# A change to a kernel

A Trainium2 kernel in raw Bass. Each change is traced through the code before it is run; then its result is given, and at the end why.

## The inputs

From the reference program:

~~~python
D_MODEL = 1024
BATCH = 1
SEQ = 1024
DEPTH = 1
DEC_BATCH = 8
DEC_SEQ = 4
PAST_LEN = 8192
PAGE_SIZE = 128
BRANCH_WIDTH = D_MODEL // 2
N_BRANCHES = 3
CONV_A_WIDTH = 31
CONV_A_GROUPS = 8
SGU_CHUNK = 128
SGU_HEADS = 8
CONV_C_WIDTH = 3
N_GROUPS = 4
EXPERTS_PER_GROUP = 8
N_EXPERTS = N_GROUPS * EXPERTS_PER_GROUP
TOP_K = 2
D_FF_EXPERT = D_MODEL // 2
MOE_BLOCK = 128
IN_COLS = 7 * BRANCH_WIDTH + N_BRANCHES * D_MODEL
EPS = 1e-6
kernel_name = "hybrid_conv_sgu_shortconv_hmoe_step"
_drawn_inputs = setup_inputs
def setup_inputs(seed: int = 0) -> dict:
    key = jax.random.key(seed)
    k = jax.random.split(key, 30)
    L, D, W, E, F = DEPTH, D_MODEL, BRANCH_WIDTH, N_EXPERTS, D_FF_EXPERT
    f32 = jnp.float32
    def nrm(i, shape, s):
        return jax.random.normal(k[i], shape, f32) * s
    return {
        "x_prompt": nrm(0, (BATCH, SEQ, D), 1.0),
        "x_sample": nrm(1, (DEC_BATCH, DEC_SEQ, D), 1.0),
        "c_prompt": nrm(2, (BATCH, D), 1.0),
        "c_sample": nrm(3, (DEC_BATCH, D), 1.0),
        "state_conv_a": nrm(4, (L, DEC_BATCH, CONV_A_WIDTH - 1, W), 0.5),
        "state_conv_c": nrm(5, (L, DEC_BATCH, CONV_C_WIDTH - 1, W), 1.0),
        "norm1_g": 1.0 + nrm(6, (L, D), 0.02),
        "norm2_g": 1.0 + nrm(7, (L, D), 0.02),
        "w_ada": nrm(8, (L, D, 6 * D), 0.3 * D ** -0.5),
        "b_ada": nrm(9, (L, 6 * D), 0.02),
        "w_in": nrm(10, (L, D, IN_COLS), D ** -0.5),
        "a_dw_w": nrm(11, (L, CONV_A_WIDTH, W), CONV_A_WIDTH ** -0.5),
        "a_dw_b": nrm(12, (L, W), 0.02),
        "a_norm_g": 1.0 + nrm(13, (L, W), 0.02),
        "a_norm_b": nrm(14, (L, W), 0.02),
        "b_norm_g": 1.0 + nrm(15, (L, W), 0.02),
        "b_norm_b": nrm(16, (L, W), 0.02),
        "b_spatial_w": nrm(17, (L, SGU_HEADS, SGU_CHUNK, SGU_CHUNK), SGU_CHUNK ** -0.5),
        "b_spatial_b": 1.0 + nrm(18, (L, SGU_HEADS, SGU_CHUNK), 0.02),
        "c_conv_w": nrm(19, (L, CONV_C_WIDTH, W), CONV_C_WIDTH ** -0.5),
        "w_branch": nrm(20, (L, N_BRANCHES, W, D), W ** -0.5),
        "w_out": nrm(21, (L, D, D), D ** -0.5),
        "w_router_g": nrm(22, (L, D, N_GROUPS), D ** -0.5),
        "b_router_g": nrm(23, (L, N_GROUPS), 0.01),
        "w_router_e": nrm(24, (L, D, E), D ** -0.5),
        "b_router_e": nrm(25, (L, E), 0.01),
        "w1": nrm(26, (L, E, D, F), D ** -0.5),
        "w3": nrm(27, (L, E, D, F), D ** -0.5),
        "w2": nrm(28, (L, E, F, D), F ** -0.5),
        "final_norm_g": 1.0 + nrm(29, (D,), 0.02),
    }
def setup_inputs(seed=0):
    import zlib
    import numpy as np
    out = dict(_drawn_inputs(seed))
    spreads = {}
    factors = {'norm2_g': 6.913,
     'a_dw_b': 8.0,
     'a_norm_g': 8.0,
     'a_norm_b': 8.0,
     'b_norm_g': 2.907,
     'b_norm_b': 2.8,
     'b_spatial_b': 8.0,
     'b_router_g': 8.0,
     'b_router_e': 8.0,
     'final_norm_g': 2.92}
    for name, (base, spread) in spreads.items():
        noise = np.random.default_rng([zlib.crc32(name.encode()), seed]).standard_normal(out[name].shape)
        drawn = base * np.exp(spread * noise) if base else spread * noise
        out[name] = __import__('jax').numpy.asarray(drawn.astype(out[name].dtype))
    for name, factor in factors.items():
        out[name] = (out[name] * factor).astype(out[name].dtype)
    return out
~~~

## The kernel

This version passes the check below. Parts that the changes do not touch are left out, as marked.

~~~python
import numpy as np
import concourse.bass as bass
from concourse import mybir
from contextlib import ExitStack
F32 = mybir.dt.float32
F32R = mybir.dt.float32r
BF16 = mybir.dt.bfloat16
I32 = mybir.dt.int32
U32 = mybir.dt.uint32
ALU = mybir.AluOpType
ACT = mybir.ActivationFunctionType
AX = mybir.AxisListType
P = 128
D = 1024
KD = D // P
W = D // 2
CW = W // P
SEQ, NS, TS = 1024, 8, 4
SMP = NS * TS
HALF = SEQ // 2
PT = HALF // P
TOK = SEQ + SMP
NT = 2 * PT + 1
KA, KC = 31, 3
HA, HC = KA - 1, KC - 1
# ... lines 26 to 29 left out
EPS = 1e-6
NB_A, NB_C, NB_B = 0, 2, 1
# ... lines 32 to 40 left out
GC0 = B0 + 2 * CW
GB0 = GC0 + 2 * KD
# ... lines 43 to 46 left out
AS, CS = HA + TS, HC + TS
NPAR = KA + KC + 3 + NS * HC
PAR_B, PAR_G, PAR_S, PAR_H = KA + KC, KA + KC + 1, KA + KC + 2, KA + KC + 3
# ... lines 50 to 53 left out
def build(nc, x_prompt, x_sample, c_prompt, c_sample, state_conv_a, state_conv_c, norm1_g, norm2_g,
# ... lines 55 to 59 left out
    with ctx:
        def sem(name):
            return ctx.enter_context(nc.semaphore(name))
# ... lines 63 to 74 left out
        def sb(name, shape, dt=F32):
            t, top[0] = at(name, shape, dt, top[0])
            return t
        TG = [HALF, HALF + SMP]
        TM = TG[1]
# ... lines 80 to 92 left out
        h_hi = sb("h_hi", [P, KD, TM], F32R)
        h_lo = sb("h_lo", [P, KD, TM], F32R)
# ... lines 95 to 99 left out
        act1_hi = sb("act1_hi", [P, CW, TM], F32R)
        act1_lo = sb("act1_lo", [P, CW, TM], F32R)
# ... lines 102 to 104 left out
        v_tok = sb("v_tok", [P, PT + 1, W])
# ... lines 106 to 110 left out
        a_in = sb("a_in", [P, CW, HA + HALF + NS * AS])
        conv = sb("conv", [P, CW, TM])
        xs = sb("xs", [P, 2, D])
        sig = sb("sig", [P, TM])
        chb = sb("chb", [P, TM])
        vT = sb("vT", [P, TM])
        g_at = top[0]
        gq = sb("gq", [P, TM])
        gt = sb("gt", [P, TM])
        htmp, _ = at("htmp", [P, KD, P], F32, g_at)
        ot = [sb(f"ot{s}", [P, TM]) for s in range(2)]
        p_in = sb("p_in", [P, HC + HALF + NS * CS])
        cv = sb("cv", [P, TM])
# ... lines 124 to 129 stand in the diff
        bn_g = sb("bn_g", [P, W])
        bn_b = sb("bn_b", [P, W])
        parT = sb("parT", [P, CW, NPAR])
        n1T = sb("n1T", [P, KD])
        modT = sb("modT", [P, 3 * KD, 9])
        blk64 = sb("blk64", [P, P])
        blk2 = sb("blk2", [P, 2])
# ... lines 137 to 144 stand in the diff
        ny = sb("ny", [P, NT])
        nt_ = sb("nt_", [P, NT])
        r2y = sb("r2y", [P, NT])
        rw = sb("rw", [P, KD, NR])
        rb = sb("rb", [P, NR])
# ... lines 150 to 156 left out
        junk, _ = at("junk", [P, D], F32, act0_at)
# ... lines 158 to 167 left out
        hist, o = at("hist", [HA * TS, 2, W], F32, o)
# ... lines 169 to 190 left out
        yin, _ = at("yin", [P, 2, 2, D], F32, h_at)
# ... lines 192 to 241 left out
        z_free = [sem(f"z_free{s}") for s in range(2)]
        whi_ok, wlo_ok = sem("whi_ok"), sem("wlo_ok")
        item_mm = sem("item_mm")
        x_sq, x_n = sem("x_sq"), sem("x_n")
        hhi_ok, hlo_ok = sem("hhi_ok"), sem("hlo_ok")
        chi_ok, clo_ok = sem("chi_ok"), sem("clo_ok")
# ... lines 248 to 254 stand in the diff
        ot_ok = sem("ot_ok")
        xres_in = sem("xres_in")
        x1_sq = sem("x1_sq")
        ab_in = sem("ab_in")
        h2_ok, h2_out, x1_out = sem("h2_ok"), sem("h2_out"), sem("x1_out")
        st_out = sem("st_out")
        block = ctx.enter_context(nc.Block())
        H2 = TM // 2
        def zv(s, g):
            return z[s][:, 0, 0:HALF] if g == 0 else z[s][:, :, 0:H2]
        def tv(ap, g):
            return ap[:, 0:HALF] if g == 0 else ap[:, 0:TM].rearrange("p (b t) -> p b t", b=2)
        def chunk(t, i):
            return t[:, i, :] if isinstance(i, int) else \
                t[:, bass.ds(i, 1), :].rearrange("p o t -> p (o t)")
# ... lines 270 to 276 left out
        def seqs(ap):
            return ap.rearrange("p (n t) -> p n t", n=NS)
# ... lines 279 to 282 left out
        def slot_use(g, u):
            return NI // 2 * g + u
# ... lines 285 to 287 left out
        def use(s, *name):
            QFILL[name], QUSE[name] = (s, qn[s]), (s, qf[s])
            qn[s] += 1
            qf[s] += name[0] != "ada"
# ... lines 292 to 298 left out
        for t in range(PT):
            use(t % 2, "xT", 0, t)
        for g in range(2):
            if g:
                for i in range(PT):
                    use(0, "h2T", 0, i), use(1, "lg", 0, i)
            else:
                use_ada(range(4, 12))
            for i in range(CW):
                use(0, "vT", g, i)
            for t in range(PT + g):
# ... lines 310 to 321 stand in the diff
            use(0, "oT", g, 0), use(1, "oT", g, 1)
            if g == 0:
                use(0, "xT", 1, PT)
            for n in range(2, KD):
                use(n % 2, "oT", g, n)
        for i in range(PT + 1):
            use(0, "h2T", 1, i), use(1, "lg", 1, i)
        use(0, "rank"), use(1, "cnt"), use(1, "pos"), use(1, "list")
        def q_wait_free(pe, *name, more=0):
            s, n = QUSE[name]
            if n:
                pe.wait_ge(q_free[s], n + more)
            return s
        def q_wait_ready(eng, *name, more=0):
            s, n = QFILL[name]
            eng.wait_ge(q_ready[s], n + 1 + more)
            return s
        def q_wait_read(eng, *name, more=0):
            s, n = QUSE[name]
            eng.wait_ge(q_free[s], n + 1 + more)
# ... lines 342 to 345 left out
        def tiles(g):
            return [(t, P) for t in range(PT)] + ([(PT, SMP)] if g else [])
# ... lines 348 to 350 left out
        XT = [(g, t, rows) for g in range(2) for t, rows in tiles(g)]
        XN = {(g, t): n for n, (g, t, _) in enumerate(XT)}
        XUSE = {(g, t): sum(1 for gg, tt, _ in XT[:n] if tt % 2 == t % 2) for n, (g, t, _) in enumerate(XT)}
# ... lines 354 to 368 left out
        def dense_done(eng):
# ... lines 370 to 373 left out
            q_wait_read(eng, "lg", 1, PT)
# ... lines 375 to 660 left out
        def moe_vector(dve):
            def tt(out, a, b, op):
                return dve.tensor_tensor(out, a, b, op)
            def rsqrt(y, v, t):
                dve.drain()
                dve.tensor_scalar(y.bitcast(I32), v.bitcast(I32), 1, None, ALU.logical_shift_right)
                dve.drain()
                dve.tensor_scalar(y.bitcast(I32), y.bitcast(I32), -1, MAGIC, ALU.mult, ALU.add)
                for _ in range(3):
                    dve.drain()
                    tt(t, y, y, ALU.mult)
                    dve.drain()
                    dve.scalar_tensor_tensor(t, v, -0.5, t, ALU.mult, ALU.mult)
                    dve.drain()
                    last = dve.scalar_tensor_tensor(y, t, 1.5, y, ALU.add, ALU.mult)
                return last
# ... lines 677 to 827 left out
        def _(sp):
# ... lines 829 to 874 left out
        def _(pool):
            def x_load(g, t):
                s, rows = t % 2, dict(tiles(g))[t]
                if XUSE[g, t]:
                    gl, tl, _ = [k for k in XT if k[1] % 2 == s][XUSE[g, t] - 1]
                    q_wait_ready(pool, "xT", gl, tl)
                pool.dma_start(xs[0:rows, s, :], x_rows(g, t)).then_inc(x_in[s], 16)
# ... lines 882 to 898 left out
            pool.memset(a_in[:, :, 0:HA], 0.0).then_inc(consts, 1)
# ... lines 900 to 941 left out
            for j in range(12):
                pool.wait_ge(modr_ok, j + 1)
                pool.dma_start(mod_dram[:, j * 512:(j + 1) * 512], modr[:, j % 2, :]).then_inc(mod_out[j % 2], 16)
                if j == 3:
# ... lines 946 to 949 left out
                    for n in range(NS):
                        pool.dma_start(wsS[n * TS:(n + 1) * TS, :, n * TS:(n + 1) * TS],
                                       wsT[0:TS, :, 0:TS]).then_inc(bd_in, 16)
            def tail_out(g, t, rows):
                r0 = t * P + g * PT * P
                pool.dma_start(x1_dram[bass.ds(r0, rows), :], chunk(xres, t)[0:rows, :]).then_inc(x1_out, 16)
# ... lines 956 to 962 stand in the diff
                    pool.dma_start(new_a_sample[0, :, 0:HA - TS, :], state_conv_a[0, :, TS:HA, :]).then_inc(st_out, 16)
                    q_wait_read(pool, "stA")
                    q_wait_read(pool, "stC")
                    pool.dma_start(new_a_prompt[0, 0], xs[0:HA, 0, 0:W]).then_inc(st_out, 16)
                    pool.dma_start(new_c_prompt[0, 0], xs[0:HC, 1, 0:W]).then_inc(st_out, 16)
                    for n in range(NS):
                        pool.dma_start(new_a_sample[0, n, HA - TS:HA, :], xs[n * TS:(n + 1) * TS, 0, W:D]).then_inc(st_out, 16)
                        pool.dma_start(new_c_sample[0, n], xs[n * TS + TS - HC:(n + 1) * TS, 1, W:D]).then_inc(st_out, 16)
                    pool.wait_ge(v_out, 16)
                pool.wait_ge(blo_ok, CW * (g + 1))
                for t, rows in tiles(g):
# ... lines 974 to 982 left out
                q_wait_read(pool, "oT", g, KD - 1)
# ... lines 984 to 988 left out
            for off, buf in ((3, B2), (4, A2)):
                for n in range(NS):
                    pool.dma_start(buf[n * TS:(n + 1) * TS, :],
                                   mod_dram[1 + n:2 + n, off * D:(off + 1) * D].to_broadcast([TS, D])).then_inc(ab_in, 16)
# ... lines 993 to 995 left out
        def _(act):
            act.dma_start(crow[0:1, :], c_prompt).then_inc(c_in, 16)
            act.dma_start(crow[1:9, :], c_sample).then_inc(c_in, 16)
            def par(dst, src):
# ... lines 1000 to 1021 left out
            def x_square(g, t):
# ... lines 1023 to 1026 left out
                if n:
                    act.wait_ge(x_sq, n)
                act.activation(conv_flat[0:rows, 0:D], xs[0:rows, t % 2, :], ACT.Square,
                               accum_out=ssq[0:rows, n:n + 1]).then_inc(x_sq, 1)
            def h_round(g, t):
                rows = dict(tiles(g))[t]
                q_wait_read(act, "xT", g, t)
                if g and t == 0:
                    act.wait_ge(item_mm, item_no(0, O0 // 2, 0))
                act.activation(h_hi[:, :, t * P:t * P + rows], htmp[:, :, 0:rows], ACT.Copy).then_inc(hhi_ok, 1)
            def w_round(g, u, s, kn=KD):
                act.wait_ge(w_in_sem[s], slot_use(g, u) * 16 + 16)
# ... lines 1039 to 1043 left out
            s = q_wait_ready(act, "par")
            act.activation(parT[:], q[s][:, 0, 0:CW * 64].rearrange("p (c n) -> p c n", n=64)[:, :, 0:NPAR],
                           ACT.Copy).then_inc(q_free[s], 1)
            s = q_wait_ready(act, "n1")
            act.activation(n1T[:], q[s][:, 0, 0:KD], ACT.Copy).then_inc(q_free[s], 1)
            s = q_wait_ready(act, "hist")
# ... lines 1050 to 1054 left out
            s = q_wait_ready(act, "ws")
            act.activation(wsT[:], q[s][:, :, :].rearrange("p b (h t) -> p (b h) t", t=P), ACT.Copy).then_inc(q_free[s], 1)
            q_wait_read(act, "par")
            q_wait_read(act, "ws")
            act.activation(p_hist[:], parT[:, :, PAR_H:NPAR], ACT.Copy).then_inc(aux_ok, 1)
# ... lines 1060 to 1065 left out
            def tail_squares(g):
                q_wait_read(act, "oT", g, KD - 1)
                if g:
                    q_wait_read(act, "lg", 0, PT - 1)
# ... lines 1070 to 1074 left out
            def tail_tile(g, t, rows=P):
                s = q_wait_ready(act, "h2T", g, 0, more=t)
                act.activation(h2T[:, :, 0:rows], q[s][:, :, :].rearrange("p b (k t) -> p (b k) t", t=P)[:, :, 0:rows],
                               ACT.Copy).then_inc(q_free[s], 1)
            for g in range(2):
                T = TG[g]
                def a_chunk(i):
                    act.wait_ge(item_mm, item_no(g, i, 0) + 1)
                    if g or first(i):
                        act.wait_ge(z_free[1], slot_use(g, i))
                    act.activation(tv(sig, g), zv(0, g), ACT.Sigmoid).then_inc(z_free[0], 1)
# ... lines 1086 to 1094 left out
                def c_chunk(i, u, s0):
                    for k in range(3):
                        uk, s = u + (s0 + k) // 2, (s0 + k) % 2
                        if k == 0:
                            act.wait_ge(item_mm, item_no(g, uk, s) + 1)
                            act.activation(tv(chb, g), zv(s, g), ACT.Copy).then_inc(z_free[s], 1)
                        w_round(g, uk + 1, s)
                        if k == 2:
                            act.wait_ge(z_free[s], slot_use(g, uk) + 1)
                            act.activation(chunk(act0_hi, i)[:, 0:T], cv[:, 0:T], ACT.Copy).then_inc(chi_ok, 1)
                if g == 0:
                    q_wait_ready(act, "ada", 11)
# ... lines 1107 to 1111 left out
                def b_item(i, s):
# ... lines 1113 to 1115 left out
                    act.wait_ge(z_free[1 - s], slot_use(g, u) + s)
# ... lines 1117 to 1119 left out
                def b_chunk(i, kn=KD):
                    b_item(i, 0)
                    w_round(g, i + (B0 // 2 + 1), 0)
                    b_item(i, 1)
                    w_round(g, i + (B0 // 2 + 1), 1, kn)
                    s = q_wait_ready(act, "vT", g, 0, more=i)
                    if g:
                        act.activation(v_tok[0:SMP, PT, bass.ds(i * P, P)], q[s][0:SMP, 1, 0:P], ACT.Copy)
                    act.activation(v_tok[:, 0:PT, bass.ds(i * P, P)],
                                   q[s][:, 0, :].rearrange("p (t c) -> p t c", c=P), ACT.Copy).then_inc(q_free[s], 1)
# ... lines 1130 to 1134 left out
                def gate(n0, i, k0=KD, k1=CW):
                    u = i + n0 // 2
                    act.wait_ge(item_mm, item_no(g, u, 0) + 1)
                    act.wait_ge(z_free[1], slot_use(g, u))
                    act.activation(tv(sig, g), zv(0, g), ACT.Sigmoid).then_inc(z_free[0], 1)
                    if k0:
                        w_round(g, u + 1, 0, k0)
                        w_round(g, u + 1, 1, k1)
                with act.Fori(0, KD) as i:
                    gate(GC0, i)
                if g == 0:
                    for s in range(2):
                        act.wait_ge(mod_out[s], 16 * 6)
                else:
                    act.wait_ge(h2_out, 16 * PT)
                    q_wait_read(act, "lg", 0, PT - 1)
                act.wait_ge(bb_ok, PT + g * (PT + 1))
# ... lines 1152 to 1157 stand in the diff
                        act.activation(xs[0:SMP, k, W:D], q[s][0:SMP, 1, :], ACT.Copy).then_inc(q_free[s], 1)
                def squares(cs):
                    for c in cs:
                        q_wait_read(act, "mu", g, c)
                        act.activation(a_in[:, c, 0:T], conv[:, c, 0:T], ACT.Square).then_inc(asq_ok, 1)
                def silus(cs):
                    for c in cs:
                        n = CW * g + c
                        q_wait_read(act, "bc", g, c)
                        if n:
                            act.wait_ge(af_ok, n)
                        gain, shift = parT[:, c, PAR_G:PAR_G + 1], parT[:, c, PAR_S:PAR_S + 1]
                        act.activation(gq[:, 0:T], conv[:, c, 0:T], ACT.Sigmoid, bias=shift, scale=gain)
# ... lines 1171 to 1184 stand in the diff
                    act.wait_ge(alo_ok, CW)
                    x_square(1, 0)
                    x_square(1, 1)
                gate(GA0, KD - 1, None)
                def out_item(j, s, ready=None):
                    u = j + O0 // 2
                    act.wait_ge(item_mm, item_no(g, u, s) + 1)
                    if first(j) or g:
                        if isinstance(j, int):
                            q_wait_ready(act, "oT", g if j else 0, 2 * j - 2 + s if j else KD - 2 + s)
                        else:
                            q_wait_ready(act, "oT", g, 2 + s, more=j - 2)
# ... lines 1197 to 1201 left out
                    last.then_inc(ot_ok if g else z_free[s], 1)
# ... lines 1203 to 1228 left out
        def _(dve):
            def tt(out, a, b, op):
                return dve.tensor_tensor(out, a, b, op)
            def rsqrt(y, v, t):
                dve.drain()
                dve.tensor_scalar(y.bitcast(I32), v.bitcast(I32), 1, None, ALU.logical_shift_right)
                dve.drain()
                dve.tensor_scalar(y.bitcast(I32), y.bitcast(I32), -1, MAGIC, ALU.mult, ALU.add)
                for _ in range(3):
                    dve.drain()
                    tt(t, y, y, ALU.mult)
                    dve.drain()
                    dve.scalar_tensor_tensor(t, v, -0.5, t, ALU.mult, ALU.mult)
                    dve.drain()
                    last = dve.scalar_tensor_tensor(y, t, 1.5, y, ALU.add, ALU.mult)
                return last
            def w_low(g, u, s, kn=KD):
                dve.wait_ge(whi_ok, split_no(g, u, s) + 1)
                tt(w_lo[s][:, 0:kn, :], w_raw[s][:, 0:kn, :], w_hi[s][:, 0:kn, :].bitcast(F32),
                   ALU.subtract).then_inc(wlo_ok, 1)
            def x_norm(g, t):
                n, rows = XN[g, t], dict(tiles(g))[t]
                dve.wait_ge(x_sq, n + 1)
# ... lines 1252 to 1257 left out
            def x_mod(g, t):
                rows = dict(tiles(g))[t]
                dve.drain()
                s = q_wait_ready(dve, "xT", g, t)
# ... lines 1262 to 1278 left out
                tt(h_lo[:, :, t * P:t * P + rows], htmp[:, :, 0:rows],
                   h_hi[:, :, t * P:t * P + rows].bitcast(F32), ALU.subtract).then_inc(hlo_ok, 1)
# ... lines 1281 to 1315 left out
            def conv_taps(g, c, k, first_tap=False):
                src = chunk(a_in, c)
                wt = parT[:, c, k:k + 1] if isinstance(k, int) else parT[:, c, bass.ds(k, 1)]
                parts = [(conv[:, c, 0:HALF], src[:, bass.ds(k, HALF)])]
                if g:
                    parts.append((seqs(conv[:, c, HALF:TM]),
                                  src[:, HA + HALF:].rearrange("p (n t) -> p n t", t=AS)[:, :, bass.ds(k, TS)]))
                dve.drain()
                for out, x in parts:
                    if first_tap:
                        last = dve.tensor_scalar(out, x, wt, parT[:, c, PAR_B:PAR_B + 1], ALU.mult, ALU.add)
                    else:
                        last = dve.scalar_tensor_tensor(out, x, wt, out, ALU.mult, ALU.add)
                return last
# ... lines 1330 to 1338 left out
            def tail_logits(g, t, rows=P):
# ... lines 1340 to 1342 left out
                tt(dst, q[s][0:rows, 0, 0:NR], rb[0:rows, :], ALU.add).then_inc(q_free[s], 1)
            def tail_start(g):
                nt = PT + g
# ... lines 1346 to 1351 left out
            for g in range(2):
                T = TG[g]
                def a_chunk(i):
                    w_low(g, i + 1, 0)
                    s = 1
                    dve.wait_ge(z_free[0], slot_use(g, i) + 1)
# ... lines 1358 to 1363 left out
                    last.then_inc(z_free[1], 1)
# ... lines 1365 to 1370 left out
                if g == 0:
                    dve.wait_ge(consts, N_CONST)
                    q_wait_read(dve, "hist")
# ... lines 1374 to 1389 left out
                def c_chunk(i, u, s0, taps):
# ... lines 1391 to 1398 left out
                    dve.wait_ge(z_free[sh], slot_use(g, uh) + 1)
# ... lines 1400 to 1404 left out
                    last.then_inc(z_free[sc], 1)
# ... lines 1406 to 1411 left out
                    for k in range(KC):
                        dve.drain()
                        wt = parT[:, i, KA + k:KA + k + 1] if isinstance(i, int) else \
                            parT[:, bass.ds(i, 1), KA + k:KA + k + 1].rearrange("p a b -> p (a b)")
                        parts = [(cv[:, 0:HALF], p_in[:, k:k + HALF])]
# ... lines 1417 to 1419 left out
                        for out, x in parts:
                            if k == 0:
                                dve.tensor_scalar(out, x, wt, None, ALU.mult)
                            else:
                                dve.scalar_tensor_tensor(out, x, wt, out, ALU.mult, ALU.add)
                    for k in taps[len(taps) // 2:]:
                        conv_taps(g, 0, k)
                    dve.drain()
                    dve.wait_ge(item_mm, item_no(g, ub, sb_) + 1)
                    tt(tv(cv, g), zv(sb_, g), tv(cv, g), ALU.mult).then_inc(z_free[sb_], 1)
                    w_low(g, ub + 1, sb_)
                    n = i + CW * g
                    dve.wait_ge(chi_ok, n + 1)
                    tt(chunk(act0_lo, i)[:, 0:T], cv[:, 0:T], chunk(act0_hi, i)[:, 0:T].bitcast(F32),
                       ALU.subtract).then_inc(clo_ok, 1)
                conv_taps(g, 0, 0, True)
# ... lines 1436 to 1442 stand in the diff
                    dve.wait_ge(gq_ok, n + 1)
                    dve.tensor_scalar(gt[:, 0:T], gq[:, 0:T], GELU1, GELU0, ALU.mult, ALU.add)
                    dve.drain()
                    tt(tv(gt, g), tv(gt, g), zv(s, g), ALU.mult).then_inc(gt_ok, 1)
                    dst = vT
                    if s == 0:
                        if first(i):
                            q_wait_ready(dve, "vT", g, 0, more=i - 1)
                        out = tv(vT, g)
                    else:
                        out = tv(chunk(u_sb, i), g)
                    dve.wait_ge(gs_ok, n + 1)
                    tt(out, tv(gq, g), zv(s, g), ALU.mult).then_inc(z_free[s], 1)
# ... lines 1456 to 1474 stand in the diff
                        w_low(g, u + 1, 0, k0)
                    dve.wait_ge(z_free[0], slot_use(g, u) + 1)
                    dve.wait_ge(item_mm, item_no(g, u, 1) + 1)
                    m = chunk(macc, i)
                    if b == NB_C:
                        tt(tv(m, g), zv(1, g), tv(sig, g), ALU.mult).then_inc(z_free[1], 1)
                    else:
                        tt(tv(chb, g), zv(1, g), tv(sig, g), ALU.mult).then_inc(z_free[1], 1)
                        dve.drain()
                        last = tt(m[:, 0:T], m[:, 0:T], chb[:, 0:T], ALU.add)
                        if b == NB_A:
# ... lines 1486 to 1505 stand in the diff
                    src = q[s][:, 0, 0:CW * rows].rearrange("p (c t) -> p c t", t=rows)
                    ut = u_sb[:, :, t * P:t * P + rows]
                    dve.drain()
                    if rows == P:
                        tt(tmp, src, s_bias[:], ALU.add).then_inc(q_free[s], 1)
                    else:
                        for c in range(CW):
                            last = tt(seqs(tmp[:, c, :]), seqs(src[:, c, :]),
                                      s_bias[:, c:c + 1, 0:TS].to_broadcast([P, NS, TS]), ALU.add)
# ... lines 1515 to 1535 stand in the diff
                if g:
                    spatial(PT, SMP)
                for c in range(CW):
                    dve.wait_ge(bhi_ok, CW * g + c + 1)
                    tt(act1_lo[:, c, 0:T], u_sb[:, c, 0:T], act1_hi[:, c, 0:T].bitcast(F32), ALU.subtract).then_inc(blo_ok, 1)
                def parts_of(c, s):
                    p = [(conv[:, c, 0:HALF], q[s][:, 0, :])]
                    return p + [(conv[:, c, HALF:TM], q[s][:, 1, 0:SMP])] if g else p
                def centre(cs):
                    for c in cs:
                        s = q_wait_ready(dve, "mu", g, c)
                        for x, m in parts_of(c, s):
                            last = tt(x, x, m, ALU.subtract)
# ... lines 1549 to 1555 stand in the diff
                        last = dve.tensor_scalar(rs_v[0:rows, cc, t, :], src[0:rows, cc, t, :], EPS, None, ALU.add)
                    last.then_inc(q_free[s], 1)
                    a, b, c = (x[:, cc, :, :].rearrange("p c t j -> p (c t j)") for x in (rs_y, rs_v, rs_t))
                    rsqrt(a, b, c).then_inc(rs_ok, 1)
                def normed(c):
                    s = q_wait_ready(dve, "bc", g, c)
# ... lines 1562 to 1564 left out
                def silus(cs):
                    normed(cs[0])
                    for c in cs:
                        n = CW * g + c
                        if c + 1 in cs:
                            normed(c + 1)
                        dve.wait_ge(ay_ok, n + 1)
# ... lines 1572 to 1594 stand in the diff
                    x_norm(1, 0)
                    x_norm(1, 1)
                gated(NB_A, GA0, KD - 1, None)
                def out_smp(j, s):
                    if not g:
# ... lines 1600 to 1603 left out
                    tt(seqs(ot[s][:, HALF:TM]), seqs(zsample(s)), g1.unsqueeze(2).to_broadcast([P, NS, TS]),
                       ALU.mult).then_inc(z_free[s], 1)
                def out_add(j, s):
                    if isinstance(j, int):
                        q_wait_ready(dve, "oT", g, 2 * j + s)
                    else:
                        q_wait_ready(dve, "oT", g, 2 + s, more=j - 1)
# ... lines 1611 to 1615 left out
                    tt(x, q[s][:, 0, :].rearrange("p (t c) -> p t c", c=P), x, ALU.add).then_inc(q_free[s], 1)
# ... lines 1617 to 1656 left out
        def _(pe):
# ... lines 1658 to 1666 left out
            s = q_wait_free(pe, "hist")
# ... lines 1668 to 1672 left out
            s = q_wait_free(pe, "ws")
# ... lines 1674 to 1676 left out
            s = q_wait_free(pe, "sic")
# ... lines 1678 to 1681 left out
            q_wait_read(pe, "sic")
# ... lines 1683 to 1706 left out
            def item(g, u, s, hi, lo, kn=KD):
                pe.wait_ge(wlo_ok, split_no(g, u, s) + 1)
                if g or first(u):
                    pe.wait_ge(z_free[s], slot_use(g, u))
                for b, t0, t1 in halves(g):
                    for k in range(kn):
                        out = z[s][:, b, 0:t1 - t0]
                        pe.matmul(out, w_hi[s][:, k, :], hi[:, k, t0:t1], start=(k == 0), stop=False)
                        pe.matmul(out, w_hi[s][:, k, :], lo[:, k, t0:t1], start=False, stop=False)
                        last = pe.matmul(out, w_lo[s][:, k, :], hi[:, k, t0:t1], start=False, stop=(k == kn - 1))
                last.then_inc(item_mm, 1)
# ... lines 1718 to 1724 left out
            def logits(g, t, rows=P):
                q_wait_read(pe, "h2T", g, 0, more=t)
# ... lines 1727 to 1731 left out
            for g in range(2):
                T = TG[g]
                pe.wait_ge(hlo_ok, PT + g * (PT + 1))
# ... lines 1735 to 1747 left out
                if g == 0:
                    for j in range(4, 12):
                        if j == 4:
                            q_wait_free(pe, "ada", 4)
# ... lines 1752 to 1756 left out
                def v_chunk(i):
# ... lines 1758 to 1761 left out
                    pe.wait_ge(z_free[0], slot_use(g, i + B0 // 2) + 1)
# ... lines 1763 to 1767 left out
                def pairs(n0, lo, hi_, xh, xl):
                    if hi_ == lo + 1:
                        item(g, lo + n0 // 2, 0, h_hi, h_lo)
                        item(g, lo + n0 // 2, 1, xh, xl, CW)
                        return
                    with pe.Fori(lo, hi_) as i:
                        item(g, i + n0 // 2, 0, h_hi, h_lo)
                        item(g, i + n0 // 2, 1, xh, xl, CW)
                pe.wait_ge(clo_ok, CW * (g + 1))
                pairs(GC0, 0, PT, act0_hi, act0_lo)
                def spatial(t, rows=P):
                    s = q_wait_free(pe, "sp", g, t)
                    pe.wait_ge(vn_ok, PT + g * (PT + 1))
                    if t == PT:
                        pe.wait_ge(bd_in, 16 * NS)
                    for h in range(HEADS):
                        ws = wsT[:, h, :] if t < PT else wsS[:, h, :]
                        last = pe.matmul(q[s][64 * (h % 2):64 * (h % 2) + 64, 0, (h // 2) * rows:(h // 2 + 1) * rows],
                                         v_tok[0:rows, t, 64 * h:64 * h + 64], ws, start=True, stop=True)
                    last.then_inc(q_ready[s], 1)
                spatial(0)
                for i in range(PT, KD):
                    if i - PT + 1 < PT:
                        spatial(i - PT + 1)
                    elif g:
                        spatial(PT, SMP)
                    pairs(GC0, i, i + 1, act0_hi, act0_lo)
                if g:
                    for name, src, n in (("stA", a_tail, HA), ("stC", p_tail, HC)):
                        s = q_wait_free(pe, name)
                        for c in range(CW):
# ... lines 1799 to 1842 stand in the diff
                pairs(GA0, 1, KD, act0_hi, act0_lo)
                def out_item(j, s):
                    u = j + O0 // 2
                    pe.wait_ge(w_in_sem[s], slot_use(g, u) * 16 + 16)
                    pe.wait_ge(z_free[s], slot_use(g, u))
# ... lines 1848 to 1852 left out
                def out_transpose(j, s):
                    if isinstance(j, int):
                        q_wait_free(pe, "oT", g, 2 * j + s)
                    else:
                        pe.wait_ge(q_free[s], QUSE["oT", g, 2 + s][1] + (j - 1))
                    pe.wait_ge(z_free[s], slot_use(g, j + O0 // 2) + 1)
# ... lines 1859 to 1892 left out
def kernel(**inputs):
# ... lines 1894 to 1897 left out
    for name in _INS:
        a = np.ascontiguousarray(inputs[name])
        arrays[f"in_{name}_dram"] = a
        args.append(nc.dram_tensor(f"in_{name}_dram", a.shape, mybir.dt.from_np(a.dtype), kind="ExternalInput").ap())
    for i, shape in enumerate(_OUTS):
        args.append(nc.dram_tensor(f"out_{i}_dram", shape, F32, kind="ExternalOutput").ap())
# ... lines 1904 to 1906 left out
~~~

## The check

Each version is built for the chip and then run in the instruction-level simulator with its race detector on. The run must end, and the outputs must be finite and agree with the reference within bounds. A version can fail by a data race, a semaphore race, a deadlock, NaN or inf, wrong values, a read of memory that it has not written, or a refusal by the build. The simulator fills memory that was never written with NaN and refuses most reads of bytes that still belong to an earlier tile.

## Change 1, to the kernel above

~~~diff
--- before.py
+++ after.py
@@ -124,6 +124,7 @@
         a_tail = sb("a_tail", [P, CW, HA + SMP])
         p_tail = sb("p_tail", [P, CW, HC + SMP])
         p_hist = sb("p_hist", [P, CW, NS * HC])
+        tap_s = sb("tap_s", [P, 2, 2, SMP])
         wsT = sb("wsT", [P, HEADS, P])
         wsS = sb("wsS", [SMP, HEADS, SMP])
         s_bias = sb("s_bias", [P, CW, P])
@@ -137,8 +138,8 @@
         rs_v = sb("rs_v", [P, CW, PT + 1, 2])
         rs_y = sb("rs_y", [P, CW, PT + 1, 2])
         rs_t = sb("rs_t", [P, CW, PT + 1, 2])
-        bn6 = sb("bn6", [P, 6])
-        mv = sb("mv", [P, 2])
+        bn6 = sb("bn6", [P, PT + 1, 6])
+        mv = sb("mv", [P, PT + 1, 2])
         ssq = sb("ssq", [P, NT])
         ssq2 = sb("ssq2", [P, NT])
         nv = sb("nv", [P, NT])
@@ -248,7 +249,7 @@
         gt_ok, gs_ok, gq_ok = sem("gt_ok"), sem("gs_ok"), sem("gq_ok")
         vT_ok, vn_ok, v_out = sem("vT_ok"), sem("vn_ok"), sem("v_out")
         bb_ok, bhi_ok, blo_ok = sem("bb_ok"), sem("bhi_ok"), sem("blo_ok")
-        cnv_ok = sem("cnv_ok")
+        cnv_ok, cnvp_ok = sem("cnv_ok"), sem("cnvp_ok")
         asq_ok, rs_ok, ay_ok, af_ok, ahi_ok, alo_ok = (
             sem(n) for n in ("asq_ok", "rs_ok", "ay_ok", "af_ok", "ahi_ok", "alo_ok"))
         macc_ok = sem("macc_ok")
@@ -310,12 +311,11 @@
                 use(t % 2, "sp", g, t)
             if g:
                 use(0, "stA"), use(1, "stC")
-            for c in range(3):
+            for c in range(CW):
                 use(c % 2, "mu", g, c)
-            use(1, "var", g, 0)
-            for c in range(3):
+            use(1, "var", g)
+            for c in range(CW):
                 use(c % 2, "bc", g, c)
-            use(0, "mu", g, 3), use(1, "var", g, 3), use(0, "bc", g, 3)
             if g == 0:
                 for t in range(PT):
                     use(t % 2, "xT", 1, t)
@@ -956,7 +956,43 @@
                 n_ = before_wait(pool, PT * g + t + 1)
                 pool.wait_ge(h2_ok, n_)
                 pool.dma_start(h2_dram[bass.ds(r0, rows), :], h2s[0:rows, :]).then_inc(h2_out, 16)
+            def conv_taps(g):
+                q_wait_read(pool, "par")
+                q_wait_read(pool, "hist")
+                pool.wait_ge(z_free[1], slot_use(g, CW - 1) + 1)
+                pool.wait_ge(x_sq, (PT, 2 * PT + 1)[g])
+                if g:
+                    pool.wait_ge(alo_ok, CW)
+                pool.wait_ge(hlo_ok, (PT, 2 * PT + 1)[g])
+                samples = a_in[:, 2:4, HA + HALF:].rearrange("p c (n t) -> p c n t", t=AS)
+                def product(k):
+                    for c in range(2):
+                        wt, bias = parT[:, 2 + c, k:k + 1], parT[:, 2 + c, PAR_B:PAR_B + 1]
+                        parts = [(a_in[:, 2 + c, k:k + HALF], conv[:, 2 + c, 0:HALF] if k == 0 else
+                                  xs[:, k % 2, c * HALF:(c + 1) * HALF])]
+                        if g:
+                            parts.append((samples[:, c, :, k:k + TS], seqs(conv[:, 2 + c, HALF:TM]) if k == 0 else
+                                          seqs(tap_s[:, k % 2, c, :])))
+                        for x, out in parts:
+                            if k == 0:
+                                pool.tensor_scalar(out, x, wt, bias, ALU.mult, ALU.add)
+                            else:
+                                pool.tensor_scalar(out, x, wt, None, ALU.mult)
+                product(0)
+                product(1)
+                for k in range(1, KA):
+                    pool.drain()
+                    if k + 1 < KA:
+                        product(k + 1)
+                    if g:
+                        sums = conv[:, 2:4, HALF:TM]
+                        pool.tensor_tensor(sums, tap_s[:, k % 2, :, :], sums, ALU.add)
+                    sums = conv[:, 2:4, 0:HALF]
+                    last = pool.tensor_tensor(sums, xs[:, k % 2, :].rearrange("p (c t) -> p c t", c=2), sums, ALU.add)
+                last.then_inc(cnvp_ok, 1)
+                pool.drain()
             for g in range(2):
+                conv_taps(g)
                 if g == 1:
                     pool.wait_ge(vn_ok, 2 * PT + 1)
                     pool.dma_start(new_v_sample[0].rearrange("n t c -> (n t) c"), v_tok[0:SMP, PT, :]).then_inc(v_out, 16)
@@ -1152,6 +1188,7 @@
                 for c in range(CW):
                     act.activation(act1_hi[:, c, 0:T], u_sb[:, c, 0:T], ACT.Copy).then_inc(bhi_ok, 1)
                 if g:
+                    act.wait_ge(cnvp_ok, 2)
                     for k, rows in ((0, HA), (1, HC)):
                         s = q_wait_ready(act, ("stA", "stC")[k])
                         act.activation(xs[0:rows, k, 0:W], q[s][0:rows, 0, :], ACT.Copy)
@@ -1171,14 +1208,13 @@
                         act.activation(gt[:, 0:T], conv[:, c, 0:T], ACT.Identity, bias=shift, scale=gain).then_inc(ay_ok, 1)
                         act.wait_ge(af_ok, n + 1)
                         act.activation(act0_hi[:, c, 0:T], conv[:, c, 0:T], ACT.Copy).then_inc(ahi_ok, 1)
-                squares(range(3))
+                squares(range(CW))
                 gate(GB0, 0)
-                silus(range(3))
-                with act.Fori(1, KD - 1) as i:
+                silus([0, 1])
+                gate(GB0, 1)
+                silus([2, 3])
+                with act.Fori(2, KD) as i:
                     gate(GB0, i)
-                squares([3])
-                gate(GB0, KD - 1)
-                silus([3])
                 with act.Fori(0, KD - 1) as i:
                     gate(GA0, i)
                 if g == 0:
@@ -1436,7 +1472,6 @@
                 with dve.Fori(0, CW // 2) as i:
                     c_chunk(i * 2, i * 3 + C0 // 2, 0, [i * 15 + (1 + k) for k in range(8)])
                     c_chunk(i * 2 + 1, i * 3 + (C0 // 2 + 1), 1, [i * 15 + (9 + k) for k in range(7)])
-                cnv = [CW * g]
                 def b_item(i, s):
                     n = i * 2 + (2 * CW * g + s)
                     u = i + B0 // 2
@@ -1456,19 +1491,19 @@
                 def b_chunk(i, taps, kn=KD):
                     b_item(i, 0)
                     w_low(g, i + (B0 // 2 + 1), 0)
-                    for k in taps[:4]:
+                    for k in taps[:1]:
                         conv_taps(g, 1, k)
                     b_item(i, 1)
                     w_low(g, i + (B0 // 2 + 1), 1, kn)
-                    for k in taps[4:]:
+                    for k in taps[1:]:
                         conv_taps(g, 1, k)
                 if g:
                     dve.wait_ge(x1_out, 16 * PT)
                 conv_taps(g, 1, 0, True)
-                b_chunk(0, range(1, 9))
+                b_chunk(0, range(1, 3))
                 with dve.Fori(1, CW - 1) as i:
-                    b_chunk(i, [i * 8 + (k + 1) for k in range(8)])
-                b_chunk(CW - 1, range(25, 31), CW)
+                    b_chunk(i, [i * 2 + (k + 1) for k in range(2)])
+                b_chunk(CW - 1, range(7, 9), CW)
                 def gated(b, n0, i, k0=KD, k1=CW):
                     u = i + n0 // 2
                     if k0:
@@ -1486,20 +1521,27 @@
                             last.then_inc(macc_ok, 1)
                     if k0:
                         w_low(g, u + 1, 1, k1)
-                def v_norm(t, rows=P):
-                    v = chunk(v_tok, t)[0:rows, :]
-                    dve.bn_stats(bn6[0:rows, :], v)
+                def v_stats():
+                    nt = PT + g
+                    for t, rows in tiles(g):
+                        dve.bn_stats(bn6[0:rows, t, :], v_tok[0:rows, t, :])
                     dve.drain()
-                    dve.bn_aggr(mv[0:rows, :], bn6[0:rows, :])
+                    for t, rows in tiles(g):
+                        dve.bn_aggr(mv[0:rows, t, :], bn6[0:rows, t, :])
                     dve.drain()
-                    dve.tensor_scalar(nv[0:rows, 0:1], mv[0:rows, 1:2], EPS, None, ALU.add)
-                    rsqrt(ny[0:rows, 0:1], nv[0:rows, 0:1], nt_[0:rows, 0:1])
+                    dve.tensor_scalar(nv[:, 0:nt], mv[:, 0:nt, 1:2].rearrange("p t o -> p (t o)"), EPS, None, ALU.add)
+                    rsqrt(ny[:, 0:nt], nv[:, 0:nt], nt_[:, 0:nt])
+                def v_norm(ts):
+                    vs = [(t, r, v_tok[0:r, t, :]) for t, r in tiles(g) if t in ts]
                     dve.drain()
-                    dve.tensor_scalar(v, v, mv[0:rows, 0:1], ny[0:rows, 0:1], ALU.subtract, ALU.mult)
+                    for t, r, v in vs:
+                        dve.tensor_scalar(v, v, mv[0:r, t, 0:1], ny[0:r, t:t + 1], ALU.subtract, ALU.mult)
                     dve.drain()
-                    tt(v, v, bn_g[0:rows, :], ALU.mult)
+                    for t, r, v in vs:
+                        tt(v, v, bn_g[0:r, :], ALU.mult)
                     dve.drain()
-                    tt(v, v, bn_b[0:rows, :], ALU.add).then_inc(vn_ok, 1)
+                    for t, r, v in vs:
+                        tt(v, v, bn_b[0:r, :], ALU.add).then_inc(vn_ok, 1)
                 def spatial(t, rows=P):
                     s = q_wait_ready(dve, "sp", g, t)
                     tmp = gt[:, 0:CW * rows].rearrange("p (c t) -> p c t", t=rows)
@@ -1515,21 +1557,21 @@
                         last.then_inc(q_free[s], 1)
                     dve.drain()
                     tt(ut, tmp, ut, ALU.mult).then_inc(bb_ok, 1)
-                conv_taps(g, 2, 0, True)
                 q_wait_read(dve, "vT", g, CW - 1)
-                if g:
-                    v_norm(PT, SMP)
-                with dve.Fori(0, PT) as i:
+                k = 9
+                for i in range(KD):
                     gated(NB_C, GC0, i)
-                    v_norm(i)
-                    for k in range(3):
-                        conv_taps(g, 2, i * 3 + (1 + k))
-                k = 1 + 3 * PT
-                for i in range(PT, KD):
-                    gated(NB_C, GC0, i)
-                    spatial(i - PT)
-                    for _ in range(4 if i < KD - 2 else 5):
-                        last = conv_taps(g, 2, k)
+                    if i == 0:
+                        v_stats()
+                    elif i < 3:
+                        v_norm((2 * i - 2, 2 * i - 1))
+                    elif i == 3:
+                        if g:
+                            v_norm((PT,))
+                    else:
+                        spatial(i - PT)
+                    for _ in range((2, 2, 2, 4, 3, 3, 3, 3)[i]):
+                        last = conv_taps(g, 1, k)
                         k += 1
                 assert k == KA
                 last.then_inc(cnv_ok, 1)
@@ -1549,7 +1591,7 @@
                         last.then_inc(q_free[s], 1)
                 def inverse(cs):
                     c0, n = cs[0], len(cs)
-                    s = q_wait_ready(dve, "var", g, c0)
+                    s = q_wait_ready(dve, "var", g)
                     src = q[s][:, 0, 0:CW * (PT + 1) * 2].rearrange("p (c t j) -> p c t j", c=CW, j=2)
                     cc = slice(c0, c0 + n)
                     for t, rows in tiles(g):
@@ -1572,23 +1614,14 @@
                         tt(conv[:, c, 0:T], gq[:, 0:T], gt[:, 0:T], ALU.mult).then_inc(af_ok, 1)
                         dve.wait_ge(ahi_ok, n + 1)
                         tt(act0_lo[:, c, 0:T], conv[:, c, 0:T], act0_hi[:, c, 0:T].bitcast(F32), ALU.subtract).then_inc(alo_ok, 1)
-                centre(range(3))
-                conv_taps(g, 3, 0, True)
+                centre(range(CW))
                 gated(NB_B, GB0, 0)
-                inverse(range(3))
-                silus(range(3))
-                with dve.Fori(1, KD - 2) as i:
+                inverse(range(CW))
+                silus([0, 1])
+                gated(NB_B, GB0, 1)
+                silus([2, 3])
+                with dve.Fori(2, KD) as i:
                     gated(NB_B, GB0, i)
-                    for k in range(5):
-                        conv_taps(g, 3, i * 5 + (k - 4))
-                gated(NB_B, GB0, KD - 2)
-                for k in range(26, 31):
-                    last = conv_taps(g, 3, k)
-                last.then_inc(cnv_ok, 1)
-                centre([3])
-                gated(NB_B, GB0, KD - 1)
-                inverse([3])
-                silus([3])
                 with dve.Fori(0, KD - 1) as i:
                     gated(NB_A, GA0, i)
                 if g == 0:
@@ -1799,44 +1832,42 @@
                             transposed(q[s][0:n, 0, c * P:(c + 1) * P], src[:, c, 0:n])
                             last = transposed(q[s][0:SMP, 1, c * P:(c + 1) * P], src[:, c, n:n + SMP])
                         last.then_inc(q_ready[s], 1)
-                def mean(c, n_cnv):
+                def mean(c):
                     s = q_wait_free(pe, "mu", g, c)
-                    pe.wait_ge(cnv_ok, n_cnv)
+                    pe.wait_ge(cnv_ok if c < 2 else cnvp_ok, g + 1)
                     last = pe.matmul(q[s][:, 0, :], blk64[:], conv[:, c, 0:HALF], start=True, stop=True)
                     if g:
                         last = pe.matmul(q[s][:, 1, 0:SMP], blk64[:], conv[:, c, HALF:TM], start=True, stop=True)
                     last.then_inc(q_ready[s], 1)
                 def variance(cs):
-                    s = q_wait_free(pe, "var", g, cs[0])
+                    s = q_wait_free(pe, "var", g)
                     for c in cs:
                         pe.wait_ge(asq_ok, CW * g + c + 1)
                         for t, rows in tiles(g):
                             o = (c * (PT + 1) + t) * 2
                             last = pe.matmul(q[s][0:rows, 0, o:o + 2], a_in[:, c, t * P:t * P + rows], blk2[:], start=True, stop=True)
                     last.then_inc(q_ready[s], 1)
-                def spread(c, n_rs):
+                def spread(c):
                     s = q_wait_free(pe, "bc", g, c)
-                    pe.wait_ge(rs_ok, n_rs)
+                    pe.wait_ge(rs_ok, g + 1)
                     for t, rows in tiles(g):
                         for j in range(2):
                             last = pe.matmul(q[s][64 * j:64 * j + 64, t // PT, (t % PT) * P:(t % PT) * P + rows],
                                              rs_y[0:rows, c, t, j:j + 1].to_broadcast([rows, 64]),
                                              ident[0:rows, 0:rows], start=True, stop=True)
                     last.then_inc(q_ready[s], 1)
-                for c in range(3):
-                    mean(c, 2 * g + 1)
+                for c in range(CW):
+                    mean(c)
+                item(g, GB0 // 2, 0, h_hi, h_lo)
+                variance(range(CW))
                 pe.wait_ge(blo_ok, CW * (g + 1))
-                item(g, GB0 // 2, 0, h_hi, h_lo)
-                variance(range(3))
                 item(g, GB0 // 2, 1, act1_hi, act1_lo, CW)
-                for c in range(3):
-                    spread(c, 2 * g + 1)
-                pairs(GB0, 1, KD - 1, act1_hi, act1_lo)
-                mean(3, 2 * g + 2)
-                item(g, GB0 // 2 + KD - 1, 0, h_hi, h_lo)
-                variance([3])
-                item(g, GB0 // 2 + KD - 1, 1, act1_hi, act1_lo, CW)
-                spread(3, 2 * g + 2)
+                spread(0)
+                spread(1)
+                pairs(GB0, 1, 2, act1_hi, act1_lo)
+                spread(2)
+                spread(3)
+                pairs(GB0, 2, KD, act1_hi, act1_lo)
                 item(g, GA0 // 2, 0, h_hi, h_lo)
                 pe.wait_ge(alo_ok, CW * (g + 1))
                 item(g, GA0 // 2, 1, act0_hi, act0_lo, CW)
~~~

### Trace

1. The hunks in order.
- `tap_s` [128,2,2,32] is new SBUF scratch.
- `bn6` becomes [128,5,6] and `mv` becomes [128,5,2].
- New semaphore `cnvp_ok`.
- Use table: "mu" and "bc" run c=0..3 on slot c%2, with one "var" on slot 1.
- New Pool `conv_taps(g)`: reads `a_in` chunks 2 and 3 and `parT`, writes `conv[:, 2:4]`, `xs`, `tap_s`, increments `cnvp_ok`.
- ACT waits `cnvp_ok>=2` before its `xs` writes at g=1.
- ACT order: four squares, silus split [0,1] and [2,3].
- DVE `cnv` removed; `b_chunk` takes two taps of chunk 1.
- `v_norm` split into `v_stats` over all tiles and `v_norm(ts)`.
- DVE gate loop unrolled, finishing chunk 1; one `cnv_ok` increment per g.
- `inverse` key changed; DVE chunk 3 taps removed.
- PE `mean`, `variance`, `spread` reordered; the `blo_ok` wait moved down.

2. `v_stats`, writers of `mv`. `tiles(0)` is (0..3, 128 rows). `tiles(1)` adds (4, 32 rows). `dve.bn_aggr(mv[0:rows, t, :], bn6[0:rows, t, :])` is the only printed writer. At g=0 it fills columns t=0..3 on all 128 partitions. At g=1 it fills them again and fills t=4 on partitions 0..31 only.

3. `v_stats`, reader of `mv`: `dve.tensor_scalar(nv[:, 0:nt], mv[:, 0:nt, 1:2]..., EPS, None, ALU.add)`. At g=0, nt=4 and everything read is written. At g=1, nt=5, so the read covers `mv[32:128, 4, 1]`. Does anything write those bytes first? `mv` comes from `sb`, and column 4 is new with this change. The diff adds no memset. An existing `memset(mv[:])` in the Pool constants would cover it, but those lines are left out. The old `v_norm` read only `mv[0:rows]` after writing it. On the printed lines, 96 partitions of column 4 are read unwritten at g=1, i=0, on every schedule.

4. Where the value goes. `nv[32:128, 4]` is computed from those bytes, and `rsqrt` carries the result into `ny` and `nt_` there. `v_norm((PT,))` uses `ny[0:32, 4:5]` and `mv[0:32, 4, 0:1]` only, so no output depends on those lanes. The fault is the read itself, or a NaN on the way. `inverse` has a similar shape: `rs_v[0:rows, cc, t, :]` is written per tile and `rsqrt` runs over all of `rs_v[:, cc, :, :]`, including t=4 at g=0. The passing code either initialises `rs_v` in unseen lines or such a read is tolerated; the printed lines do not decide this, and it tempers step 3 without supplying a writer for `mv`.

5. Pool taps inside the engine. `product(0)` writes `conv[:, 2+c, 0:512]`, `product(1)` writes `xs[:, 1]`. Trip k=1: drain, `product(2)` writes `xs[:, 0]`, the add reads `xs[:, 1]` and `conv`. Trip k=2: drain, `product(3)` writes `xs[:, 1]`, whose reader preceded the drain. Trip k=30: no product, the add reads `xs[:, 0]`, written at k=29. Each read-after-write has `pool.drain()` between. `tap_s[:, k%2]` follows the same parity and both c are written before the add. At k=30, g=1 the sample add comes before `last`; both touch the same partitions per Q7 core, and the Trainium skill, "TensorE: Matmul & The Clock Gate", gives GPSIMD as strict FIFO per Q7. Reads of `a_in` reach column 30+512=542=HA+HALF, and the sample index 30+4=34=AS. All operands are SBUF fp32.

6. Pool against `a_in` writers. `pool.wait_ge(z_free[1], slot_use(g, 3)+1)` matches DVE `a_chunk(3)` ending in `last.then_inc(z_free[1], 1)`. The history copy for g=1 (lines 1365 to 1389) is left out, so whether it precedes that increment cannot be read. ACT `squares` overwrites `a_in[:, c]` after `q_wait_read(act, "mu", g, c)`, which follows PE `mean(c)` and its `cnvp_ok>=g+1` for c=2,3. That write is ordered.

7. Pool against other users of `xs`. At g=0, `x_sq>=4` and `hlo_ok>=4` cover the four tiles' squares, and `h_lo` follows the transposes. At g=1, 9 = 4+5 tiles. Later `x_load(1, ·)` issues from the Pool queue; its placement is in lines left out, but `conv_taps(0)` ends with `pool.drain()` before the rest of that loop trip. The ACT writes to `xs` at g=1 wait `cnvp_ok>=2`. The `stA` DMAs follow on Pool after the drain.

8. Pool against `conv`. `x_square` writes `conv_flat[:, 0:1024]` as junk and `x_sq` covers it. At g=1 `alo_ok>=4` covers the last DVE read of `conv` in g=0, which follows `ahi_ok`. DVE has `dve.wait_ge(x1_out, 16*PT)` before its own chunk 1 tap at g=1, and Pool has no such wait. What that wait protects depends on the aliasing of `xres`, which is left out. Pool itself issues those DMAs, and issue is not completion, so this stays a possible race.

9. Deadlock. At g=1 Pool waits for `z_free[1]` of g=1 and `hlo_ok>=9`. These need the g=1 loads and g=0 tail work issued earlier in the Pool trip for g=0, which precede `conv_taps(1)` in program order. `tail_out` placement is unseen; if DVE's `x1_out>=64` depended on DMAs after `conv_taps(1)`, that wait still comes after the a-chunks and c-chunks, so Pool can proceed. PE order: mu0..3, item slot 0, var, item slot 1, bc0, bc1, pair 1, bc2, bc3. DVE: `centre(0..3)`, gated 0, `inverse`, silus[0,1], gated 1, silus[2,3]. Gated 0 needs item slot 1, which follows `variance`, which needs `asq_ok` 4, given before ACT's gate 0. `spread(1)` on slot 1 needs "var" freed by `inverse`, reached after gated 0. ACT silus[2,3] follows gate 1, which needs pair 1, issued after `spread(1)`; `normed(1)` does not block it. No cycle appears.

10. Counts. Chunk 1 taps: 0; 1,2; i=1 gives 3,4; i=2 gives 5,6; 7,8; then 9 plus 2+2+2+4+3+3+3+3=22 reaches 31=KA. `cnv_ok`, `cnvp_ok` and `rs_ok` rise once per g and are waited at g+1. `vn_ok` rises 4 at g=0 and 5 at g=1, by i=3. PE `spatial(0)` waits for 4 or 9 after pairs 0..3, and DVE reaches i=3 from those items alone. Slot 1 order is mu1, mu3, var, bc1, bc3 on both sides.

11. Moved `blo_ok` wait. Slot 0 of the item reads `h_hi` and `h_lo` only; `act1_lo` is read by slot 1, which sits after the wait. Closed by `pe.wait_ge(blo_ok, CW*(g+1))`. Space grows by 512+96+32 bytes; the total cannot be formed.

12. Weighing. The read of `mv[32:128, 4, 1]` at g=1 is certain on every schedule, and no printed line writes it. The Pool ordering gaps of steps 6 and 8 are only possible and rest on unseen lines. The forecast is a stop at that read of unwritten SBUF in `v_stats` for g=1, with a race the next candidate, and a pass if the read is tolerated since no output uses it.

Verdict before the run: it reads memory that it has not written, or goes out of bounds (chance of passing: 30 in 100).

### Result

The version passed the check.

## Why change 1 passed

A near version failed with a data race:

~~~text
RaceCondition: Single-core race (core 0)
WRITE(xs_79) without proper synchronization with prior op READ(xs_79) which is Pool instruction #151, but this WRITE is only synchronized with Pool instructions through #150. The current op is SDMA packets on SWDGE queue 0 (qPoolDynamic) engines 0,1,2,3,4,5,6,7,8,9,10,11,12,13,14,15 (#29 on engine 0).
Prior Instruction I-1084 :  PL TensorTensor out=[dt.float32@conv_78_set+1088:[[2176, 128], [544, 2], [1, 512]]] in=[dt.float32@xs_79_set:[[2048, 128], [1, 1024]], dt.float32@conv_78_set+1088:[[2176, 128], [544, 2], [1, 512]]] op=AluOpType.add  update:S[cnvp_ok]++1
[cut]
~~~

From that version to this one:

~~~diff
--- before.py
+++ after.py
@@ -991,4 +991,5 @@
                     last = pool.tensor_tensor(sums, xs[:, k % 2, :].rearrange("p (c t) -> p c t", c=2), sums, ALU.add)
                 last.then_inc(cnvp_ok, 1)
+                pool.drain()
             for g in range(2):
                 conv_taps(g)
~~~

The tightest spot is `xs`, which the new Pool `conv_taps` borrows as tap scratch and which Pool-queue DMAs later refill.

The message names the prior READ as I-1084, a Pool add with `update:S[cnvp_ok]++1`. That is `last` at k=30. Its `xs` operand, `[[2048, 128], [1, 1024]]` at offset 0, is `xs[:, 0, :]`, as 30 % 2 = 0 gives. The WRITE is a SWDGE DMA synchronized only through Pool #150, and the add is #151. It is likely `x_load(1, 0)` into `xs[0:rows, 0, :]`; the message does not name it. The printed wait in `x_load` is on the PE "xT" transposes and says nothing of the add.

The rule comes from the message: in the race detector, a DMA issued on the Pool queue is ordered after Pool compute instructions only where these are known complete. The in-loop `pool.drain()` runs before each trip's add, so the last add stays open. The trailing `pool.drain()` closes it. The Trainium skill, "PSUM — Partial Sum Buffer", says a drain waits for the engine to go fully idle. Before this change no Pool compute instruction read `xs` in these lines; on Pool's side only DMAs issued from the Pool queue touched it.

The read on which the trace's forecast rested, that of `mv[32:128, 4, 1]`, is in the passing version. In the printed lines those lanes feed no output. Chip behaviour is not run.

The trace in hindsight. Step 3 holds as it was worded, for the printed lines: "96 partitions of column 4 are read unwritten at g=1, i=0, on every schedule", and it named an unseen memset as a way out. Step 4 went wrong in saying "The fault is the read itself, or a NaN on the way", and step 12 turned that into a stop. The read is real on the printed lines, but two things were assumed. One was that no unseen line initialises `mv`, which the printed lines do not show. The other was that reading never-written bytes stops the run. The check lists a read of unwritten memory among the failures, and this run did not stop, so it is likely the first assumption that failed.

Step 4 was right that "no output depends on those lanes". `v_norm((PT,))` reads only `ny[0:r, t:t + 1]` with r=32, and every step of `rsqrt` is per element. The wide `rsqrt(a, b, c)` in `inverse`, in the passing code too, pointed to an initialisation in unseen lines. Step 7 found the deciding `pool.drain()` but did not rank it as the riskiest access. The tap count in step 10 (9+22=31) and the growth of 640 bytes in step 11 recount correctly.

To carry over. When an engine borrows a DMA landing buffer as scratch, check that its last read is drained or waited on before a DMA from its own queue refills that buffer. When a widened elementwise op reads partitions that no printed line writes, look for an initialising memset in the lines left out before forecasting a failure.
